# Transformer layer with forget-biased attention, windowed pooling and a gated output

A Trainium2 kernel in raw Bass, and a series of changes to it. Each change is traced through the code, then its result is given.

The kernel gives each engine its own instruction stream and orders the streams with counting semaphores. Every projection is a sum of three matmuls over high and low parts. It fills one half of `pj` at a time; `pj_ready` counts the filled halves and `pj_free` the released ones. DMA brings a weight chunk into `w_raw`, ScalarE copies its high part into `w_h` and adds to `w_hi_done`, and GpSimd subtracts to get `w_l` and adds to `w_lo_done`. For each pair of heads, `attend` runs 19 steps on TensorE, ScalarE and VectorE. Those steps interleave scores, softmax, transposes and value products with pieces of the next job's projection, and the last phase normalises the result, adds the residual and applies a sigmoid gate.

## The inputs

The reference program's inputs, by name, type and shape:

~~~text
x: float32 [1, 1024, 1024]
p: float32 [1, 1, 1024, 256]
norm_pre: float32 [1, 1024]
norm_post: float32 [1, 1024]
w_in: float32 [1, 1024, 6160]
b_f: float32 [1, 16]
w_pool: float32 [1, 4, 256, 256]
pool_scale: float32 [1, 1024]
w_out: float32 [1, 2048, 1024]
w_pg: float32 [1, 1024, 1024]
w_pe: float32 [1, 256, 1024]
~~~

## The kernel

This version passes the check below. Parts that the changes do not touch are left out, as marked.

~~~python
from contextlib import ExitStack
import concourse.bass as bass
from concourse import mybir
F32 = mybir.dt.float32
F32R = mybir.dt.float32r
BF16 = mybir.dt.bfloat16
ACT = mybir.ActivationFunctionType
ALU = mybir.AluOpType
P = 128
D = 1024
S = 1024
KB = D // P
TB = S // P
HALF = 512
HEADS = 16
DH = 64
PAIRS = HEADS // 2
WINDOWS = (2, 4, 8, 16)
GROUPS = len(WINDOWS)
PAD = max(WINDOWS)
PLE = 256
PB = PLE // P
EPS = 1e-6
SCALE = DH ** -0.5
MASKED = -1e30
COL_Q, COL_K, COL_V, COL_Z = 0, D, 2 * D, 3 * D
COL_F = 4 * D
COL_U = COL_F + HEADS
COL_ZP = COL_U + D
JOB_PAIR = GROUPS
JOB_OUT_POOL = JOB_PAIR + PAIRS
JOB_OUT_ATTN = JOB_OUT_POOL + KB // 4
JOB_PG = JOB_OUT_ATTN + KB // 4
def first_half(job):
    return 2 + 8 * job
TILES = 2 * TB
STEPS = TILES + 3
QUADS = {}
# ... lines 39 to 41 left out
NQUADS = 2 + len(QUADS)
PLAN = [2, 2, 2, 1, 1, 1, 2, 2, 2, 2, 1, 2, 1, 1, 2, 2, 2, 2, 2]
PLAN_LATE = [1, 2, 2, 2, 1, 1, 2, 2, 2, 2, 1, 2, 1, 1, 2, 2, 2, 2, 2]
for _plan in (PLAN, PLAN_LATE):
    assert len(_plan) == STEPS and sum(_plan) == 4 * 2 * (KB // 2)
def quad_first(n):
    return (n - 2, 1) in QUADS
def pieces(plan, n):
    at = sum(plan[:n])
    return [(i // 8, i // 4 % 2, 2 * (i % 4)) for i in range(at, at + plan[n])]
FIRST_UNITS = ((0, 0), (1, 0), (0, 1), (1, 1))
def mix_blocks(n):
    at = 4 * (n + 1)
    return [divmod(i, KB) for i in range(at, min(at + 4, 2 * KB))]
def quad_blocks(n, q):
    return range(4 * q, min(4 * q + 4, n % TB + 1))
def hymba_kernel(nc, x, p, norm_pre, norm_post, w_in, b_f, w_pool, pool_scale, w_out, w_pg, w_pe, ramp, out):
    with ExitStack() as ctx:
        def sem(name):
            return ctx.enter_context(nc.semaphore(name))
        def psum(name, shape):
            return ctx.enter_context(nc.psum_tensor(name, shape, F32))
# ... lines 64 to 73 left out
        def sb(name, shape, dt=F32):
            t, place[0] = at(name, shape, dt, place[0])
            return t
# ... lines 77 to 86 left out
        mask_b = sb("mask_b", [P, P], BF16)
        ones = sb("ones", [P, P])
        gpost = sb("gpost", [P, KB])
        pscale = sb("pscale", [P, KB])
        ramp_sb = sb("ramp_sb", [P, GROUPS, PAD])
        bf_sb = sb("bf_sb", [HEADS, 1])
        ssq = sb("ssq", [P, TB])
        rms = sb("rms", [P, TB])
        rinv = sb("rinv", [P, TB])
        eps_sb = sb("eps_sb", [P, 1])
        wait_sb = sb("wait_sb", [P, 1])
        wait_act = sb("wait_act", [P, 1])
        wait_pool = sb("wait_pool", [P, 2])
        neg_max = sb("neg_max", [P, 3])
        den = sb("den", [P, 3])
        rden = sb("rden", [P, 3])
        pv_tmp = sb("pv_tmp", [P, 2, 2 * P])
        pe_raw = sb("pe_raw", [P, 2, PB, P])
        pe_h = sb("pe_h", [P, 2, PB, P], F32R)
        pe_l = sb("pe_l", [P, 2, PB, P], F32R)
        region = place[0]
        q_st, k_st = [], []
        for i in range(2):
            q_st.append(sb(f"q_st{i}", [P, 2, S], F32R))
            k_st.append(sb(f"k_st{i}", [P, 2, S], F32R))
# ... lines 112 to 139 left out
        mix_dram = nc.dram_tensor("mix_scratch", [2 * KB, P, S], F32).ap()
        c8_dram = nc.dram_tensor("c8_scratch", [HEADS, S], F32).ap()
# ... lines 142 to 227 left out
        def f32(t):
            return t.bitcast(F32)
        def half(h):
            return slice(h * HALF, (h + 1) * HALF)
        def chunk_col(job, c, pool):
            if pool:
                return job * 256 + ((COL_U if c < 2 else COL_ZP) + P * (c % 2))
            return job * P + (COL_Z, COL_Q, COL_K, COL_V)[c]
# ... lines 236 to 238 left out
            def load_w(slot, src, split):
                if split is not None:
                    sp.wait_ge(w_lo_done, split)
                sp.dma_start(w_raw[:, slot], src.rearrange("(k p) c -> p k c", p=P)).then_inc(raw_in[slot], 16)
            def load_in(job, c, pool):
                m = (job if pool else job + GROUPS) * 4 + (1 + c)
                split = m - 1 if pool else None if c == 1 else m if c == 0 else m - 1
                load_w((1 + c) % 2, w_in[0, :, bass.ds(chunk_col(job, c, pool), P)], split)
            def load_out(j):
                rows = slice(D, 2 * D) if j < KB else slice(0, D)
                load_w((1 + j) % 2, w_out[0, rows, (j % KB) * P:(j % KB + 1) * P], 4 * JOB_OUT_POOL + j)
            def load_pg(db, par):
                load_w((1 + par) % 2, w_pg[0, :, bass.ds(db * P, P)], db + 4 * JOB_PG)
# ... lines 252 to 263 left out
            def load_wp(g):
                sp.dma_start(wp_raw, w_pool[0, bass.ds(g, 1)].rearrange("g (c p) n -> p (g c) n", p=P)).then_inc(wp_in, 16)
# ... lines 266 to 292 left out
            def load_cb(pair, hd):
                sp.dma_start(cb[:, hd], c8_dram[bass.ds(pair * 2 + hd, 1), :].broadcast_to([P, S]))\
                  .then_inc(cb_in[hd], 16)
# ... lines 296 to 337 left out
            def load_p(i):
                sp.dma_start(p_raw[:], p[0, 0, i * HALF:(i + 1) * HALF].rearrange("(b t) c -> t b c", t=P)).then_inc(p_in, 16)
            def load_pe(db, par):
                sp.dma_start(pe_raw[:, par], w_pe[0, :, bass.ds(db * P, P)].rearrange("(k p) c -> p k c", p=P))\
                  .then_inc(pe_in[par], 16)
# ... lines 343 to 358 left out
            def store_out(u, db, h, b):
                sp.wait_ge(ost_done, u + 1)
                sp.dma_start(out[0, half(h), bass.ds(db * P, P)].rearrange("(b t) c -> t b c", t=P),
                             gate[:, 1, half(b)].rearrange("p (b c) -> p b c", c=P)).then_inc(out_stored[b], 16)
            def gate_loads(db, par):
                load_pg(db + 2, par)
                sp.wait_ge(pe_lo, db + 1)
                load_pe(db + 2, par)
# ... lines 367 to 380 left out
        def _(pe):
            def three(bank, a_h, a_l, b_h, b_l, start, stop, done=None):
                pe.matmul(bank, a_h, b_h, start=start, stop=False)
                pe.matmul(bank, a_h, b_l, start=False, stop=False)
                last = pe.matmul(bank, a_l, b_h, start=False, stop=stop)
                if done is not None:
                    last.then_inc(done, 1)
            def project_f(h, k0, k1):
                for k in range(k0, k1):
                    three(pj[0:HEADS, h], w_h[:, 0, k, 0:HEADS], w_l[:, 0, k, 0:HEADS], hn_h[:, k, half(h)],
                          hn_l[:, k, half(h)], k == 0, k == KB - 1, pj_ready if k == KB - 1 else None)
            def project(slot, h, k0, k1, moving):
                m_h, m_l = moving
                for k in range(k0, k1):
                    three(pj[:, h], w_h[:, slot, k], w_l[:, slot, k], m_h[:, k, half(h)], m_l[:, k, half(h)],
                          k == 0, k == KB - 1, pj_ready if k == KB - 1 else None)
            def piece(job, c, h, k0, k1, moving=(hn_h, hn_l)):
                if k0 == 0:
                    if h == 0:
                        pe.wait_ge(w_lo_done, job * 4 + (c + 2))
                    pe.wait_ge(pj_free, job * 8 + (2 * c + h + 1))
                project((1 + c) % 2, h, k0, k1, moving)
            def transpose_quad(dst, blocks):
                for n, b in enumerate(blocks):
                    last = pe.transpose(dst[:, n, :], b, ident[:])
                return last
# ... lines 407 to 416 left out
            for i in range(TB):
                turn_x(i)
                if i > TB // 2:
                    if i == TB // 2 + 1:
                        pe.wait_ge(w_lo_done, 1)
                        pe.wait_ge(xt_lo, TB)
                    k = 2 * (i - TB // 2 - 1)
# ... lines 424 to 427 left out
            def linear(g):
                pe.wait_ge(pooled, g * 2 + 2)
                pe.wait_ge(wp_lo, g + 1)
                for dc in range(2):
                    for h in range(2):
                        for c in range(2):
                            three(ps_bank[:, 2 * dc + h], wp_h[:, c, dc * P:(dc + 1) * P], wp_l[:, c, dc * P:(dc + 1) * P],
                                  pooled_h[:, c, half(h)], pooled_l[:, c, half(h)], c == 0, c == 1, lin_ready if c else None)
            def job(j):
                for c in range(4):
                    for h in range(2):
                        piece(j, c, h, 0, KB)
# ... lines 440 to 446 left out
            def scores(pair, par, n):
                hd, i = divmod(n, TB)
                t = slice(i * P, (i + 1) * P)
                if i == 0:
                    pe.wait_ge(ksw_in[hd], pair * 32 + 32)
                if n >= 2:
                    pe.wait_ge(s_shifted, pair * TILES + (n - 1))
                width = (i + 1) * P
                for c0 in range(0, width, HALF):
                    c1 = min(c0 + HALF, width)
                    diagonal = c1 == width
                    pe.matmul(ps[:, n % 2, c0:c1], q_st[par][:, hd, t], k_st[par][:, hd, c0:c1], start=True, stop=False)
                    pe.matmul(ps[:, n % 2, c0:c1], q_st[par][:, hd, t], k_sw[:, hd, c0:c1], start=False, stop=not diagonal)
                    if diagonal:
                        pe.matmul(ps[:, n % 2, c1 - P:c1], ident_b[:], mask_b[:], start=False, stop=True)\
                          .then_inc(s_ready, 1)
            def turn(pair, n, q):
                at_ = pair * NQUADS + QUADS[(n, q)]
                pe.wait_ge(p_ready, pair * TILES + (n + 1))
                pe.wait_ge(t_lo, at_)
                transpose_quad(pt, [e_sb[:, n % 3, b * P:(b + 1) * P] for b in quad_blocks(n, q)]).then_inc(t_ready, 1)
            def turn_v(pair, q):
                if q == 0:
                    pe.wait_ge(pj_free, pair * 8 + (2 + 8 * GROUPS + 8))
                else:
                    pe.wait_ge(t_lo, pair * NQUADS + q)
                transpose_quad(pt, [vT[:, b * P:(b + 1) * P] for b in range(4 * q, 4 * q + 4)]).then_inc(t_ready, 1)
            def values(pair, G):
                hd, g = divmod(G, TB // 2)
                last_quad = QUADS[(2 * G + 1, 1 if 2 * g + 1 >= 4 else 0)]
                pe.wait_ge(t_lo, pair * NQUADS + (last_quad + 1))
                if G >= 1:
                    pe.wait_ge(pv_added, pair * 8 + G)
                top = 2 * g + 1
                for b in range(top + 1):
                    c0 = P if b == top else 0
                    pe.matmul(pv[:, G % 2, c0:], v_s[:, b, hd], pt_h[G % 2][:, b, c0:], start=(b == 0), stop=False)
                    last = pe.matmul(pv[:, G % 2, c0:], v_s[:, b, hd], pt_l[G % 2][:, b, c0:], start=False, stop=(b == top))
                last.then_inc(pv_ready, 1)
            def attend(pair, par, plan, last=False):
                for n in range(STEPS):
                    fill = pieces(plan, n)
                    def filler():
                        if fill:
                            c, h, k0 = fill.pop(0)
                            if last and c == 0:
                                pe.wait_ge(mix_lo_even, h * (KB // 2) + k0 // 2 + 1)
                                pe.wait_ge(mix_lo_odd, h * (KB // 2) + k0 // 2 + 1)
                            piece(pair + (JOB_PAIR + 1), c, h, k0, k0 + 2)
                    if quad_first(n):
                        turn(pair, n - 2, 0)
                    if n < TILES:
                        if n == 0:
                            pe.wait_ge(pj_free, pair * 8 + (first_half(JOB_PAIR) + 6))
                        scores(pair, par, n)
                    if 3 <= n < TILES + 2 and not quad_first(n):
                        turn(pair, n - 2, 0)
                    filler()
                    if n == 0:
                        filler()
                    if n < 2:
                        turn_v(pair, n)
                    elif n == 2:
                        turn(pair, 0, 0)
                    elif quad_first(n):
                        turn(pair, n - 2, 1)
                    elif n == STEPS - 1:
                        values(pair, (n - 4) // 2)
                    while fill:
                        filler()
                    if n >= 4 and n % 2 == 0 and n < STEPS - 1:
                        values(pair, (n - 4) // 2)
# ... lines 519 to 537 left out
            def sum_squares(h):
                pe.wait_ge(sq_summed, 2 * KB - 1 + h)
                for i in range(4 * h, 4 * h + 4):
                    last = pe.matmul(pj[:, h, i:i + 1], gate[:, 1, i * P:(i + 1) * P], ones[:, 0:1], start=True, stop=True)
                last.then_inc(ssum_ready, 1)
            def spread(h):
                pe.wait_ge(diag_done, h + 1)
# ... lines 545 to 563 left out
            piece(JOB_PG - 1, 3, 1, KB - 1, KB, attn)
            def embed(db, par, h, done=None):
                bank = ps_bank[:, 2 * par + h]
                if h == 0:
# ... lines 568 to 575 left out
            sum_squares(1)
            def gate_half(slot, h, b, first=False, done=None, k0=0, k1=KB):
                for k in range(k0, k1):
                    if first:
# ... lines 580 to 588 left out
            for u, (db, h) in enumerate(FIRST_UNITS):
                if u < 2:
                    pe.wait_ge(w_lo_done, 4 * JOB_PG + 2 + db)
                else:
                    pe.wait_ge(sig_done, u - 1)
# ... lines 594 to 601 left out
            with pe.Fori(1, KB // 2) as a:
                for par in range(2):
                    for h in range(2):
                        u = a * 4 + (2 * par + h)
                        if h == 0:
                            pe.wait_ge(w_lo_done, a * 2 + (4 * JOB_PG + 2 + par))
                        pe.wait_ge(sig_done, u - 1)
                        gate_half((1 + par) % 2, h, h)
# ... lines 610 to 615 left out
        def _(act):
            def split_hi(slot, loads):
                act.wait_ge(raw_in[slot], loads * 16)
                act.activation(w_h[:, slot], w_raw[:, slot], ACT.Copy).then_inc(w_hi_done, 1)
            def split_next(job, c):
                act.wait_ge(pj_ready, job * 8 + (2 * c + 2))
                split_hi(c % 2, job * 2 + (c // 2 + 2))
            def x_quads(i):
# ... lines 624 to 630 left out
            for i in range(TB):
# ... lines 632 to 637 left out
                if i == 4:
                    act.wait_ge(raw_in[0], 16)
                    act.activation(w_h[:, 0, :, 0:HEADS], w_raw[:, 0, :, 0:HEADS], ACT.Copy).then_inc(w_hi_done, 1)
            x_quads(TB - 2)
            x_quads(TB - 1)
            split_hi(1, 1)
            act.wait_ge(pj_free, 2)
            act.activation(gate[0:HEADS, 1], gate[0:HEADS, 0], ACT.Abs).then_inc(f_act, 1)
            act.wait_ge(f_act, 1)
            act.activation(gate[0:HEADS, 1], gate[0:HEADS, 1], ACT.Exp, scale=-1.0).then_inc(f_act, 1)
            act.wait_ge(f_act, 2)
            act.activation(gate[0:HEADS, 1], gate[0:HEADS, 1], ACT.Ln, bias=1.0).then_inc(f_act, 1)
            def z_half(job, c, h, dst):
                act.wait_ge(pj_ready, job * 8 + (3 + 2 * c + h))
                act.activation(dst, pj[:, h], ACT.Tanh, scale=0.5).then_inc(z_tanh, 1)
            def pool_job(g, first=False):
# ... lines 654 to 668 left out
            with act.Fori(1, GROUPS) as g:
                pool_job(g)
            def evacuate(pair, par, stored, c, h):
                if c == 0 and h == 0:
                    act.wait_ge(gate_stored[par], stored * 16)
                if c == 0:
                    z_half(pair + JOB_PAIR, c, h, gate[:, par, half(h)])
                elif c < 3:
                    act.wait_ge(pj_ready, pair * 8 + (first_half(JOB_PAIR) + 1 + 2 * c + h))
                    for hd in range(2):
                        rows = slice(DH * hd, DH * hd + DH)
                        act.activation((q_st, k_st)[c - 1][par][rows, hd, half(h)], pj[rows, h], ACT.Copy).then_inc(pj_hi, 1)
            for c in range(4):
                split_next(GROUPS, c)
                for h in range(2):
                    evacuate(0, 0, GROUPS, c, h)
            def quad_hi(pair, n, q):
                act.wait_ge(t_ready, pair * NQUADS + (QUADS[(n, q)] + 1))
                G = n // 2
                if G >= 2 and n % 2 == 0 and q == 0:
                    act.wait_ge(pv_ready, pair * 8 + (G - 1))
                bs = quad_blocks(n, q)
                act.activation(pt_h[G % 2][:, bs[0]:bs[-1] + 1, (n % 2) * P:(n % 2 + 1) * P], pt[:, 0:len(bs)], ACT.Copy)\
                   .then_inc(t_hi, 1)
# ... lines 693 to 701 left out
            def v_copy(pair, G):
                hd = G // 4
                act.wait_ge(pv_ready, pair * 8 + (G + 1))
                if G >= 2:
                    act.wait_ge(attn_gated, pair * 8 + (G - 1))
                act.activation(pv_tmp[DH * hd:DH * hd + DH, G % 2], pv[DH * (1 - hd):DH * (1 - hd) + DH, G % 2], ACT.Copy)\
                   .then_inc(pv_copied, 1)
            def mix_high_pool(y, h):
                act.wait_ge(mix_in[h][y], 16)
                act.activation(hn_h[:, y, half(h)], hn_l_raw[:, y, half(h)], ACT.Copy).then_inc(mix_hi, 1)
            def mix_high_attn(y):
# ... lines 713 to 715 left out
                else:
                    act.wait_ge(mix_in[0][y], 32)
                    act.activation(at_h[:, y], at_l_raw[:, y], ACT.Copy).then_inc(mix_hi, 1)
            def out_copy_pool(c, h, job):
                act.wait_ge(pj_ready, first_half(job) + 2 * c + h + 1)
                act.activation(mixed[:, 4 * (job - JOB_OUT_POOL) + c, half(h)], pj[:, h], ACT.Copy).then_inc(pj_free, 1)
            def attend(pair, nxt, par, stored, plan, last=False):
                def finished(n):
                    for c, h, k0 in pieces(plan, n) if n >= 0 else []:
                        if k0 == KB - 2:
                            if last:
                                out_copy_pool(c, h, JOB_OUT_POOL)
                            else:
                                evacuate(nxt, 1 - par, stored, c, h)
                for n in range(STEPS):
                    fill = pieces(plan, n)
                    if 3 <= n < TILES + 2:
                        quad_hi(pair, n - 2, 0)
                    if n >= 5 and n % 2:
                        v_copy(pair, (n - 5) // 2)
                    finished(n - 1)
                    if quad_first(n):
                        quad_hi(pair, n - 2, 1)
                    if n < TILES:
                        exps(pair, n)
                    if n < 2:
                        v_hi(pair, n)
                    elif n == 2:
                        quad_hi(pair, 0, 0)
                    for h, y in mix_blocks(n) if last else []:
                        mix_high_pool(y, h)
                    for c, h, k0 in fill:
                        if (h, k0) == (0, 0):
                            split_next(pair + (JOB_PAIR + 1), c)
                v_copy(pair, (STEPS - 5) // 2)
                finished(STEPS - 1)
            with act.Fori(0, 3) as a:
                attend(a * 2, a * 2 + 1, 0, a + GROUPS, PLAN)
                attend(a * 2 + 1, a * 2 + 2, 1, a + (GROUPS + 1), PLAN)
            attend(PAIRS - 2, PAIRS - 1, 0, 3 + GROUPS, PLAN)
            for h, y in mix_blocks(-1):
                mix_high_pool(y, h)
            attend(PAIRS - 1, None, 1, None, PLAN_LATE, True)
            for c in range(4):
                split_next(JOB_OUT_POOL + 1, c)
                for y in range(3 * c, min(3 * c + 3, KB)):
                    mix_high_attn(y)
                for h in range(2):
                    out_copy_pool(c, h, JOB_OUT_POOL + 1)
            def turned_again(a, c):
                for q in range(2):
                    act.wait_ge(xr_t, a * 8 + (2 * c + q + 1))
                    act.activation(xT[:, 4 * q:4 * q + 4, bass.ds(a * HALF + c * P, P)],
                                   ps_bank[:, 2 * (c % 2) + q].rearrange("p (b t) -> p b t", t=P), ACT.Copy)\
                       .then_inc(xr_done, 1)
                if c in (1, 2):
# ... lines 772 to 774 left out
            def split_pg(par, loads):
                split_hi((1 + par) % 2, loads)
            def pe_part(par, loads):
                act.wait_ge(pe_in[par], loads * 16)
                act.activation(pe_h[:, par], pe_raw[:, par], ACT.Copy).then_inc(pe_hi, 1)
# ... lines 780 to 785 left out
            def root(h):
                act.wait_ge(ssum_ready, h + 1)
                act.activation(rms[:, 4 * h:4 * h + 4], pj[:, h, 4 * h:4 * h + 4], ACT.Sqrt, bias=eps_sb[:], scale=1.0 / D)\
                   .then_inc(rr_done, 1)
            act.activation(wait_act[:], eps_sb[:], ACT.Sqrt)
            root(0)
            def h_high(n):
                h, k = divmod(n, KB)
                act.wait_ge(h_added, n + 1)
                act.activation(at_h[:, k, half(h)], mixed[:, k, half(h)], ACT.Copy).then_inc(h_hi, 1)
# ... lines 796 to 798 left out
                    act.wait_ge(oT_t, u - 1)
                act.activation(gate[:, 0, half(b)], pj[:, b], ACT.Sigmoid).then_inc(sig_done, 1)
            def out_copy(u, b, first=False):
                act.wait_ge(oT_t, u + 1)
                if not first:
                    act.wait_ge(out_stored[b], u * 8 - 8 * b)
                act.activation(gate[:, 1, half(b)].rearrange("p (b c) -> p b c", c=P), (pt[:], pv_bank)[b], ACT.Copy)\
                   .then_inc(ost_done, 1)
            for n in range(2 * KB):
                if n == 1:
                    act.wait_ge(pj_ready, first_half(JOB_PG))
                    split_pg(1, 2 * JOB_PG + 2)
                if n == 5:
                    root(1)
                h_high(n)
                if n == 8:
                    sigmoid(0, 0, True)
                if n == 12:
                    sigmoid(1, 1, True)
            sigmoid(2, 0)
            split_pg(0, 2 * JOB_PG + 2)
            pe_part(0, 2)
            out_copy(0, 0, True)
            sigmoid(3, 1)
            split_pg(1, 2 * JOB_PG + 3)
# ... lines 824 to 841 left out
        def _(pool):
            pool.memset(ident[:], 0.0).then_inc(consts, 1)
            pool.memset(ident_b[:], 0.0).then_inc(consts, 1)
            pool.memset(mask_b[:], 0.0).then_inc(consts, 1)
            pool.memset(ones[:], 1.0).then_inc(consts, 1)
            pool.wait_ge(consts, 4)
            for t in (ident, ident_b):
# ... lines 849 to 852 left out
            def lo(slot, m):
                pool.wait_ge(w_hi_done, m + 1)
                pool.tensor_tensor(w_l[:, slot], w_raw[:, slot], f32(w_h[:, slot]), ALU.subtract).then_inc(w_lo_done, 1)
            pool.wait_ge(g_in, 16)
            for i in range(1, TB, 2):
                pool.wait_ge(x_in[i], 16)
                pool.tensor_tensor(xg[:, i // 2], x_all[:, i], g_pre, ALU.mult).then_inc(xg_done, 1)
                if i == 5:
                    pool.wait_ge(w_hi_done, 1)
                    f_cols = (slice(None), 0, slice(None), slice(0, HEADS))
                    pool.tensor_tensor(w_l[f_cols], w_raw[f_cols], f32(w_h[f_cols]), ALU.subtract).then_inc(w_lo_done, 1)
            lo(1, 1)
            def job_lo(j, c):
                lo(c % 2, j * 4 + (c + 2))
            def pool_job(g):
                job_lo(g, 0)
                pool.wait_ge(wp_hi, g + 1)
                pool.tensor_tensor(wp_l, wp_raw, f32(wp_h), ALU.subtract).then_inc(wp_lo, 1)
                for c in range(1, 4):
                    job_lo(g, c)
            with pool.Fori(0, GROUPS) as g:
                pool_job(g)
            def swap_k(par, hd):
                pool.dma_start(k_sw[DH:P, hd], k_st[par][0:DH, hd]).then_inc(ksw_in[hd], 16)
                pool.dma_start(k_sw[0:DH, hd], k_st[par][DH:P, hd]).then_inc(ksw_in[hd], 16)
            def pair_weights(pair, par):
                for c in range(4):
                    job_lo(pair + (JOB_PAIR + 1), c)
                pool.wait_ge(pj_free, pair * 8 + (first_half(JOB_PAIR + 1) + 6))
                pool.wait_ge(s_ready, pair * TILES + TB)
                pool.tensor_tensor(wait_pool[:, 0:1], ones[:, 0:1], ones[:, 0:1], ALU.subtract)
                swap_k(1 - par, 0)
                pool.wait_ge(s_ready, pair * TILES + TILES)
                pool.tensor_tensor(wait_pool[:, 1:2], ones[:, 0:1], ones[:, 0:1], ALU.subtract)
                swap_k(1 - par, 1)
            for c in range(4):
                job_lo(JOB_PAIR, c)
            pool.wait_ge(pj_free, first_half(JOB_PAIR) + 6)
            swap_k(0, 0)
            swap_k(0, 1)
            with pool.Fori(0, 3) as a:
                pair_weights(a * 2, 0)
                pair_weights(a * 2 + 1, 1)
            pair_weights(PAIRS - 2, 0)
            def mix_low_attn(y):
                pool.wait_ge(mix_hi, 2 * KB + y + 1)
                pool.tensor_tensor(at_l[:, y], at_l_raw[:, y], f32(at_h[:, y]), ALU.subtract).then_inc(mix_lo_even, 1)
            for h in range(2):
                for y in range(0, KB, 2):
                    pool.wait_ge(mix_hi, KB * h + y + 1)
                    pool.tensor_tensor(hn_l[:, y, half(h)], hn_l_raw[:, y, half(h)], f32(hn_h[:, y, half(h)]), ALU.subtract)\
                        .then_inc(mix_lo_even, 1)
            for c in range(4):
                job_lo(JOB_OUT_POOL, c)
            for c in range(4):
                job_lo(JOB_OUT_POOL + 1, c)
                for y in range(3 * c, min(3 * c + 3, KB)):
                    if y % 2 == 0:
                        mix_low_attn(y)
            def pe_low(par, db):
                pool.wait_ge(pe_hi, db + 1)
                pool.tensor_tensor(pe_l[:, par], pe_raw[:, par], f32(pe_h[:, par]), ALU.subtract).then_inc(pe_lo, 1)
            pe_low(0, 0)
            pe_low(1, 1)
            with pool.Fori(JOB_OUT_ATTN, JOB_PG) as j:
                for c in range(4):
# ... lines 919 to 930 left out
        def _(dve):
            def x_quads(i):
                for q in range(2):
# ... lines 934 to 936 left out
                    dve.tensor_tensor(hn_l[:, 4 * q:4 * q + 4, cols], ps_bank[:, r % 4].rearrange("p (b t) -> p b t", t=P),
                                      f32(hn_h[:, 4 * q:4 * q + 4, cols]), ALU.subtract).then_inc(xt_lo, 1)
            dve.memset(eps_sb[:], EPS).then_inc(eps_set, 1)
            for i in range(TB):
# ... lines 941 to 957 left out
            for h in range(2):
                dve.wait_ge(pj_ready, h + 1)
                if h == 0:
                    dve.wait_ge(ssq_done, TB)
                dve.tensor_scalar(gate[0:HEADS, 0, half(h)], pj[0:HEADS, h], bf_sb[:], -1.0, ALU.add, ALU.mult)\
                   .then_inc(pj_free, 1)
            dve.memset(e_sb[:, 1, 0:PAD], 0.0).then_inc(f_steps, 1)
            dve.wait_ge(f_act, 3)
# ... lines 966 to 973 left out
            def z_half(dst, h, index):
                dve.wait_ge(z_tanh, index + 1)
                dve.scalar_tensor_tensor(out=dst, in0=dst, scalar=1.0, in1=pj[:, h], op0=ALU.add, op1=ALU.mult)\
                   .then_inc(pj_free, 1)
            def gate_linear(g):
                dve.wait_ge(pj_free, 8 * g + 10)
                if g == 0:
                    dve.wait_ge(pscale_half, 1)
                for dc in range(2):
                    for h in range(2):
                        n = 4 * g + 2 * dc + h
                        dve.wait_ge(lin_ready, n + 1)
                        dve.scalar_tensor_tensor(out=gate[:, dc, half(h)], in0=ps_bank[:, 2 * dc + h],
                                                 scalar=pscale[:, 2 * g + dc:2 * g + dc + 1], in1=gate[:, dc, half(h)],
                                                 op0=ALU.mult, op1=ALU.mult).then_inc(lin_gated, 1)
            steps = [0]
            def then(ins):
                ins.then_inc(pool_steps, 1)
                steps[0] += 1
            def pool_window(g, c):
                w = WINDOWS[g]
                u, sums, win = e_sb[:, 0, 0:S], e_sb[:, 1], e_sb[:, 2, 0:S]
                dve.wait_ge(pj_free, 8 * g + 4 + 2 * c)
                if (g, c) == (0, 0):
                    dve.wait_ge(f_steps, 1)
                then(dve.tensor_tensor_scan(sums[:, PAD:], ones[:, 0:1].broadcast_to([P, S]), u, 0.0, ALU.mult, ALU.add))
                dve.wait_ge(pool_steps, steps[0])
                then(dve.tensor_tensor(win, sums[:, PAD:], sums[:, PAD - w:PAD - w + S], ALU.subtract))
                dve.wait_ge(pool_steps, steps[0])
                then(dve.tensor_tensor(win[:, 0:PAD], win[:, 0:PAD], ramp_sb[:, g], ALU.mult))
                dve.wait_ge(pool_steps, steps[0])
                then(dve.scalar_tensor_tensor(out=win, in0=win, scalar=1.0 / w, in1=u, op0=ALU.mult, op1=ALU.subtract))
                dve.wait_ge(pool_steps, steps[0])
                if g > 0:
                    dve.wait_ge(lin_ready, 4 * g)
                then(dve.tensor_copy(pooled_h[:, c], win))
                dve.wait_ge(pool_steps, steps[0])
                dve.tensor_tensor(pooled_l[:, c], win, f32(pooled_h[:, c]), ALU.subtract).then_inc(pooled, 1)
            for g in range(GROUPS):
                if g:
                    gate_linear(g - 1)
                for c in range(4):
                    for h in range(2):
                        if c < 2:
                            dve.wait_ge(pj_ready, 8 * g + 3 + 2 * c + h)
                            dve.tensor_copy(e_sb[:, 0, half(h)], pj[:, h]).then_inc(pj_free, 1)
                        else:
                            z_half(gate[:, c - 2, half(h)], h, 4 * g + 2 * (c - 2) + h)
                    if c < 2:
                        pool_window(g, c)
            gate_linear(GROUPS - 1)
            def evacuate(pair, par, c, h):
                if c == 0:
                    z_half(gate[:, par, half(h)], h, pair * 2 + (4 * GROUPS + h))
                elif c < 3:
                    st = (q_st, k_st)[c - 1][par]
                    for hd in range(2):
                        rows, other = slice(DH * hd, DH * hd + DH), slice(DH * (1 - hd), DH * (1 - hd) + DH)
                        dve.wait_ge(pj_hi, pair * 8 + (4 * c + 2 * h + hd - 3))
                        low = dve.tensor_tensor(st[other, hd, half(h)], pj[rows, h], f32(st[rows, hd, half(h)]), ALU.subtract)
                    low.then_inc(pj_free, 1)
                else:
                    dve.wait_ge(pj_ready, pair * 8 + (8 * GROUPS + 9 + h))
                    dve.tensor_copy(vT[:, half(h)], pj[:, h]).then_inc(pj_free, 1)
            dve.wait_ge(c8_stored, 16)
            for c in range(4):
                for h in range(2):
                    evacuate(0, 0, c, h)
            def wait_scores(pair, n):
                if n % TB == 0:
                    dve.wait_ge(cb_in[n // TB], pair * 16 + 16)
                dve.wait_ge(s_ready, pair * TILES + (n + 1))
                dve.memset(wait_sb[:], 0.0)
# ... lines 1047 to 1057 left out
            def quad_lo(pair, n, q):
                G, bs = n // 2, quad_blocks(n, q)
                at_ = (slice(None), slice(bs[0], bs[-1] + 1), slice((n % 2) * P, (n % 2 + 1) * P))
                dve.wait_ge(t_hi, pair * NQUADS + (QUADS[(n, q)] + 1))
                dve.tensor_tensor(pt_l[G % 2][at_], pt[:, 0:len(bs)], f32(pt_h[G % 2][at_]), ALU.subtract)\
                   .then_inc(t_lo, 1)
            def v_lo(pair, q):
                dve.wait_ge(t_hi, pair * NQUADS + (q + 1))
                dve.tensor_tensor(v_s[:, 4 * q:4 * q + 4, :, DH:P], pt[:].rearrange("p b (h d) -> p b h d", h=2),
                                  f32(v_s[:, 4 * q:4 * q + 4, :, 0:DH]), ALU.subtract).then_inc(t_lo, 1)
            def add_and_gate(pair, par, G):
                hd = G // 4
                rows = slice(DH * hd, DH * hd + DH)
                cols = slice((G % 4) * 2 * P, (G % 4 + 1) * 2 * P)
                dve.wait_ge(pv_copied, pair * 8 + (G + 1))
                dve.tensor_tensor(pv_tmp[rows, G % 2], pv[rows, G % 2], pv_tmp[rows, G % 2], ALU.add).then_inc(pv_added, 1)
                dve.wait_ge(pv_added, pair * 8 + (G + 1))
                dve.tensor_tensor(gate[rows, par, cols], gate[rows, par, cols], pv_tmp[rows, G % 2], ALU.mult)\
                   .then_inc(attn_gated, 1)
            def mix_low_pool(y, h):
                dve.wait_ge(mix_hi, KB * h + y + 1)
                dve.tensor_tensor(hn_l[:, y, half(h)], hn_l_raw[:, y, half(h)], f32(hn_h[:, y, half(h)]), ALU.subtract)\
                   .then_inc(mix_lo_odd, 1)
            def mix_low_attn(y):
                dve.wait_ge(mix_hi, 2 * KB + y + 1)
                src = gate[:, 1] if y == KB - 1 else at_l_raw[:, y]
                dve.tensor_tensor(at_l[:, y], src, f32(at_h[:, y]), ALU.subtract).then_inc(mix_lo_odd, 1)
            def attend(pair, nxt, par, plan, last=False):
                def finished(n):
                    done = [(c, h) for c, h, k0 in pieces(plan, n) if k0 == KB - 2] if n >= 0 and not last else []
                    for c, h in done:
                        evacuate(nxt, 1 - par, c, h)
                    return done
                for n in range(STEPS):
                    if quad_first(n):
                        quad_lo(pair, n - 2, 0)
                    if n < TILES:
                        wait_scores(pair, n)
                        shift(pair, n)
                    if 3 <= n < TILES + 2 and not quad_first(n):
                        quad_lo(pair, n - 2, 0)
                    turn = n >= 5 and n % 2
                    if not finished(n - 1) and turn:
                        add_and_gate(pair, par, (n - 5) // 2)
                        turn = False
                    if quad_first(n):
                        quad_lo(pair, n - 2, 1)
                    if n < TILES:
                        normalise(pair, n)
                    if n < 2:
                        v_lo(pair, n)
                    elif n == 2:
                        quad_lo(pair, 0, 0)
                    if turn:
                        add_and_gate(pair, par, (n - 5) // 2)
                    for h, y in mix_blocks(n) if last else []:
                        if y % 2:
                            mix_low_pool(y, h)
                add_and_gate(pair, par, (STEPS - 5) // 2)
                finished(STEPS - 1)
            with dve.Fori(0, 3) as a:
                attend(a * 2, a * 2 + 1, 0, PLAN)
                attend(a * 2 + 1, a * 2 + 2, 1, PLAN)
            attend(PAIRS - 2, PAIRS - 1, 0, PLAN)
            for h, y in mix_blocks(-1):
                if y % 2:
                    mix_low_pool(y, h)
            attend(PAIRS - 1, None, 1, PLAN_LATE, True)
            for y in range(1, KB, 2):
                mix_low_attn(y)
            dve.wait_ge(mix_lo_odd, KB + KB // 2)
            dve.memset(gate[:, 1], 0.0).then_inc(sum_zeroed, 1)
            dve.wait_ge(sum_zeroed, 1)
            dve.wait_ge(pj_free, first_half(JOB_OUT_ATTN))
            def p_low(c, a):
                dve.wait_ge(p_hi, a * 2 + c)
# ... lines 1134 to 1137 left out
            def out_half(a, c, h):
                n = a * 8 + (2 * c + h)
                m = mixed[:, bass.ds(a * 4 + c, 1), half(h)].rearrange("p a s -> p (a s)")
                dve.wait_ge(pj_ready, n + (first_half(JOB_OUT_ATTN) + 1))
                dve.tensor_tensor(m, pj[:, h], m, ALU.add).then_inc(pj_free, 1)
                dve.wait_ge(pj_free, n + (first_half(JOB_OUT_ATTN) + 1))
                dve.tensor_tensor(vT[:, half(h)], m, m, ALU.mult).then_inc(squared, 1)
                dve.wait_ge(squared, n + 1)
                dve.tensor_tensor(gate[:, 1, half(h)], gate[:, 1, half(h)], vT[:, half(h)], ALU.add)\
                   .then_inc(sq_summed, 1)
# ... lines 1148 to 1158 left out
            def inverse(h):
                dve.wait_ge(rr_done, h + 1)
                dve.reciprocal(rinv[:, 4 * h:4 * h + 4], rms[:, 4 * h:4 * h + 4]).then_inc(rr_inv, 1)
                dve.wait_ge(rr_inv, h + 1)
                for i in range(4 * h, 4 * h + 4):
                    last = dve.tensor_scalar(gate[:, 0, i * P:(i + 1) * P], ident[:], rinv[:, i:i + 1], None, ALU.mult)
                last.then_inc(diag_done, 1)
            def scale(n):
                h, k = divmod(n, KB)
                if k == 0:
                    dve.wait_ge(rr_spread, h + 1)
                dve.scalar_tensor_tensor(out=mixed[:, k, half(h)], in0=mixed[:, k, half(h)], scalar=gpost[:, k:k + 1],
                                         in1=(pt[:], pv_bank)[h].rearrange("p b t -> p (b t)"),
                                         op0=ALU.mult, op1=ALU.mult).then_inc(h_scaled, 1)
            def h_low(n):
                h, k = divmod(n, KB)
                dve.wait_ge(h_hi, n + 1)
                dve.tensor_tensor(at_l[:, k, half(h)], mixed[:, k, half(h)], f32(at_h[:, k, half(h)]), ALU.subtract)\
                   .then_inc(h_lo, 1)
            inverse(0)
            for n in range(2 * KB + 2):
                if n < 2 * KB:
                    scale(n)
                if n >= 2:
                    h_low(n - 2)
                if n == 3:
                    out_half(KB // 4 - 1, 3, 1)
                if n == 6:
                    inverse(1)
            def finish(u, db, par, h, b):
                g = gate[:, 0, half(b)]
                dve.wait_ge(sig_done, u + 1)
                dve.tensor_tensor(g, ps_bank[:, 2 * par + h], g, ALU.mult).then_inc(gp_mul, 1)
                dve.wait_ge(gp_mul, u + 1)
                dve.tensor_tensor(g, g, mixed[:, bass.ds(db, 1), half(h)].rearrange("p a s -> p (a s)"), ALU.add)\
                   .then_inc(oT_done, 1)
            for u, (db, h) in enumerate(FIRST_UNITS):
                finish(u, db, db, h, u % 2)
            with dve.Fori(1, KB // 2) as a:
                for par in range(2):
                    for h in range(2):
                        finish(a * 4 + (2 * par + h), a * 2 + par, par, h, h)
_INS = ["x", "p", "norm_pre", "norm_post", "w_in", "b_f", "w_pool", "pool_scale", "w_out", "w_pg", "w_pe"]
def kernel(**inputs):
# ... lines 1203 to 1208 left out
    for name in _INS:
        a = np.ascontiguousarray(inputs[name])
        arrays[f"in_{name}"] = a
        args.append(nc.dram_tensor(f"in_{name}", a.shape, mb.dt.from_np(a.dtype), kind="ExternalInput").ap())
# ... lines 1213 to 1216 left out
    args.append(nc.dram_tensor("in_ramp", ramp.shape, mb.dt.float32, kind="ExternalInput").ap())
    args.append(nc.dram_tensor("out_0", (1, 1024, 1024), mb.dt.float32, kind="ExternalOutput").ap())
# ... lines 1219 to 1222 left out
~~~

## The check

Each version is built for the chip and then run in the instruction-level simulator with its race detector on. The run must end, and the outputs must be finite and agree with the reference within bounds. A version can fail by a data race (a PSUM bank conflict among them), a semaphore race, a deadlock, NaN or inf, wrong values, a read of memory that it has not written, or a refusal by the build. The simulator fills memory that was never written with NaN and refuses most reads of bytes that still belong to an earlier tile.

## Change 1, to the kernel above

~~~diff
--- before.py
+++ after.py
@@ -1084,10 +1084,7 @@
                 dve.tensor_tensor(at_l[:, y], src, f32(at_h[:, y]), ALU.subtract).then_inc(mix_lo_odd, 1)
             def attend(pair, nxt, par, plan, last=False):
                 def finished(n):
-                    done = [(c, h) for c, h, k0 in pieces(plan, n) if k0 == KB - 2] if n >= 0 and not last else []
-                    for c, h in done:
-                        evacuate(nxt, 1 - par, c, h)
-                    return done
+                    return [(c, h) for c, h, k0 in pieces(plan, n) if k0 == KB - 2] if n >= 0 and not last else []
                 for n in range(STEPS):
                     if quad_first(n):
                         quad_lo(pair, n - 2, 0)
~~~

The change makes `finished` in the Vector engine's `attend` only return the halves that ended, without calling `evacuate` on them. Two things are to be checked: whether `pj_free` still receives every increment that TensorE's `piece` and `attend` wait for, and whether `add_and_gate` still runs exactly once for each `G` in the order that `pv_added` and `attn_gated` count.

VectorE raises `pj_free` for two f halves, for four pool jobs of eight halves, and for the eight calls `evacuate(0, 0, c, h)`: 2 + 32 + 8 = 42. Ahead of pair 0's first `scores`, `attend` waits for `first_half(JOB_PAIR) + 6`, which is 40, and is served. `piece` for job 5 waits for 41 and 42 in chunk 0, and for 5 * 8 + 3 = 43 at chunk 1, half 0. `attend` on VectorE now calls no `evacuate`, so the count stays at 42.

`add_and_gate` stands under `if not finished(n - 1) and turn:` and under the later `if turn:`, and the first clears `turn`. Odd `n` from 5 to 17 give `G` 0 to 6 once each, and the line after the loop gives 7. This place holds.

With `PLAN`, chunk 1 begins in step 5. TensorE stops there, before step 6 issues `turn(pair, 4, 0)`. ScalarE's `quad_hi(pair, 4, 0)` waits on `t_ready` for that turn. ScalarE's own `pj_free` increments, in `out_copy_pool`, come in the last pair at the earliest. TensorE and ScalarE wait for each other: a deadlock.

Verdict: it deadlocks.

Result: the version deadlocked.

~~~text
DeadlockException: Deadlock detected!
simulate(): machine quiescent with 19 timeline(s) still parked — deadlock:
  Core 0: PE waits for ACT, ACT waits for PE.
  The program has branches, so an instruction said to be still to come may never run.
  Core 0: PE is stuck at I-1558 (Matmult, kernel.py:383): pj_free (Sem159) is 42 and must be >= 43. ACT I-5783 (Activation, kernel.py:721) would add 1, but comes 351 instructions after I-5110, where ACT is stuck; 31 more instructions would add to it.
  Core 0: ACT is stuck at I-5
~~~

## Change 2, to the kernel above

~~~diff
--- before.py
+++ after.py
@@ -96,7 +96,7 @@
         eps_sb = sb("eps_sb", [P, 1])
         wait_sb = sb("wait_sb", [P, 1])
         wait_act = sb("wait_act", [P, 1])
-        wait_pool = sb("wait_pool", [P, 2])
+        wait_pool = sb("wait_pool", [P, 3])
         neg_max = sb("neg_max", [P, 3])
         den = sb("den", [P, 3])
         rden = sb("rden", [P, 3])
@@ -744,9 +744,6 @@
                         quad_hi(pair, 0, 0)
                     for h, y in mix_blocks(n) if last else []:
                         mix_high_pool(y, h)
-                    for c, h, k0 in fill:
-                        if (h, k0) == (0, 0):
-                            split_next(pair + (JOB_PAIR + 1), c)
                 v_copy(pair, (STEPS - 5) // 2)
                 finished(STEPS - 1)
             with act.Fori(0, 3) as a:
@@ -756,6 +753,7 @@
             for h, y in mix_blocks(-1):
                 mix_high_pool(y, h)
             attend(PAIRS - 1, None, 1, None, PLAN_LATE, True)
+            act.wait_ge(w_lo_done, 4 * (JOB_OUT_POOL + 1) + 2)
             for c in range(4):
                 split_next(JOB_OUT_POOL + 1, c)
                 for y in range(3 * c, min(3 * c + 3, KB)):
@@ -875,9 +873,15 @@
             def swap_k(par, hd):
                 pool.dma_start(k_sw[DH:P, hd], k_st[par][0:DH, hd]).then_inc(ksw_in[hd], 16)
                 pool.dma_start(k_sw[0:DH, hd], k_st[par][DH:P, hd]).then_inc(ksw_in[hd], 16)
+            def job_split(job, c):
+                pool.wait_ge(pj_ready, job * 8 + (2 * c + 2))
+                pool.wait_ge(raw_in[c % 2], job * 32 + (16 * (c // 2) + 32))
+                pool.tensor_tensor(wait_pool[:, 2:3], ones[:, 0:1], ones[:, 0:1], ALU.subtract)
+                pool.tensor_copy(w_h[:, c % 2], w_raw[:, c % 2]).then_inc(w_hi_done, 1)
+                job_lo(job, c)
             def pair_weights(pair, par):
                 for c in range(4):
-                    job_lo(pair + (JOB_PAIR + 1), c)
+                    job_split(pair + (JOB_PAIR + 1), c)
                 pool.wait_ge(pj_free, pair * 8 + (first_half(JOB_PAIR + 1) + 6))
                 pool.wait_ge(s_ready, pair * TILES + TB)
                 pool.tensor_tensor(wait_pool[:, 0:1], ones[:, 0:1], ones[:, 0:1], ALU.subtract)
@@ -903,7 +907,7 @@
                     pool.tensor_tensor(hn_l[:, y, half(h)], hn_l_raw[:, y, half(h)], f32(hn_h[:, y, half(h)]), ALU.subtract)\
                         .then_inc(mix_lo_even, 1)
             for c in range(4):
-                job_lo(JOB_OUT_POOL, c)
+                job_split(JOB_OUT_POOL, c)
             for c in range(4):
                 job_lo(JOB_OUT_POOL + 1, c)
                 for y in range(3 * c, min(3 * c + 3, KB)):
@@ -1022,12 +1026,12 @@
                     if c < 2:
                         pool_window(g, c)
             gate_linear(GROUPS - 1)
-            def evacuate(pair, par, c, h):
+            def evacuate(pair, par, c, h, heads=(0, 1)):
                 if c == 0:
                     z_half(gate[:, par, half(h)], h, pair * 2 + (4 * GROUPS + h))
                 elif c < 3:
                     st = (q_st, k_st)[c - 1][par]
-                    for hd in range(2):
+                    for hd in heads:
                         rows, other = slice(DH * hd, DH * hd + DH), slice(DH * (1 - hd), DH * (1 - hd) + DH)
                         dve.wait_ge(pj_hi, pair * 8 + (4 * c + 2 * h + hd - 3))
                         low = dve.tensor_tensor(st[other, hd, half(h)], pj[rows, h], f32(st[rows, hd, half(h)]), ALU.subtract)
~~~

The change moves the high split of the attention-phase weights from `split_next` on ScalarE to a new `job_split` on GpSimd, and gives `evacuate` a defaulted `heads` argument. Two things are to be checked: whether increments of `w_hi_done` from the two engines stay in the order that `lo` counts, and whether `job_split` overwrites `w_h` only after its last readers and after `w_raw` has landed.

`job_lo(JOB_PAIR, 3)` on GpSimd waits for `w_hi_done` at 22, the count that ScalarE's `split_next(GROUPS, 3)` completes, and the first `job_split` stands behind it. Jobs 5 to 12 add 8 * 4 = 32 on GpSimd, ending at 54, and each `lo` waits for the copy just ahead of it. ScalarE resumes behind `act.wait_ge(w_lo_done, 4 * (JOB_OUT_POOL + 1) + 2)`, which is 54. Only the subtract of job 12, chunk index 3, brings `w_lo_done` there, and it follows the wait for 54. So ScalarE's increment to 55 comes after every GpSimd wait for a count up to 54.

`job_split` waits for `pj_ready` at `job * 8 + (2 * c + 2)`. With two f halves counted first, that means chunk `c - 1` has ended, and `piece` read that chunk from slot `c % 2`. TensorE had waited for its `w_lo_done`, so the old subtract is over too. The `raw_in` threshold equals `(job * 2 + c // 2 + 2) * 16`, which `split_next` used. The overwrite is ordered on both counts, and `heads=(0, 1)` leaves `evacuate` as it was.

Verdict: it passes the check.

Result: the version passed the check.

## Change 3, to the kernel above

~~~diff
--- before.py
+++ after.py
@@ -485,14 +485,17 @@
                 last.then_inc(pv_ready, 1)
             def attend(pair, par, plan, last=False):
                 for n in range(STEPS):
-                    fill = pieces(plan, n)
+                    fill = [(c, h, k, k + 2) for c, h, k in pieces(plan, n)]
+                    if quad_first(n):
+                        ahead = 2 if n % 2 else 3
+                        fill = [(c, h, k, k + 1) for c, h, k0, k1 in fill for k in (k0, k0 + 1)]
                     def filler():
                         if fill:
-                            c, h, k0 = fill.pop(0)
+                            c, h, k0, k1 = fill.pop(0)
                             if last and c == 0:
                                 pe.wait_ge(mix_lo_even, h * (KB // 2) + k0 // 2 + 1)
                                 pe.wait_ge(mix_lo_odd, h * (KB // 2) + k0 // 2 + 1)
-                            piece(pair + (JOB_PAIR + 1), c, h, k0, k0 + 2)
+                            piece(pair + (JOB_PAIR + 1), c, h, k0, k1)
                     if quad_first(n):
                         turn(pair, n - 2, 0)
                     if n < TILES:
@@ -808,7 +811,7 @@
                 if n == 1:
                     act.wait_ge(pj_ready, first_half(JOB_PG))
                     split_pg(1, 2 * JOB_PG + 2)
-                if n == 5:
+                if n == 4:
                     root(1)
                 h_high(n)
                 if n == 8:
@@ -1181,9 +1184,9 @@
                     scale(n)
                 if n >= 2:
                     h_low(n - 2)
-                if n == 3:
+                if n == 2:
                     out_half(KB // 4 - 1, 3, 1)
-                if n == 6:
+                if n == 5:
                     inverse(1)
             def finish(u, db, par, h, b):
                 g = gate[:, 0, half(b)]
~~~

The change cuts the filler matmuls of `quad_first` steps into single `k` blocks and moves `out_half`, `root(1)` and `inverse(1)` one iteration earlier. Two things are to be checked: whether the single-block calls of `piece` keep the waits, accumulation flags and `pj_ready` counts of each half, and whether the moved calls leave no cycle among the waits on `h_hi`, `ssum_ready` and `rr_done`.

`piece` waits only under `if k0 == 0:`, and `project` sets `start` at `k == 0` and `stop` and `pj_ready` at `k == KB - 1`. The comprehension turns a pair of blocks into `k0` and `k0 + 1`, in order. So block 0 alone meets the waits and block 7 alone adds to `pj_ready`, once per half. `filler` pops from the front and `while fill:` empties the list. In the last pair `k0 // 2` is the same for both blocks of a pair, so the two mix waits still cover each block.

`root(1)` at `n == 4` needs `ssum_ready` 2. `sum_squares(1)` gives it once `sq_summed` is 16, which takes the last `out_half`. On VectorE that call stands behind `h_low(0)`, which needs `h_hi` 1 from `h_high(0)`. Its `pj_ready` count, 15 + 115 = 130, is one ScalarE itself awaits at `n == 1`. `inverse(1)` at `n == 5` stands behind `h_low(3)`, which needs `h_hi` 4, and `h_high(3)` precedes `root(1)`. `root(1)` then raises `rr_done` to 2. No wait points back.

Verdict: it passes the check.

Result: the version passed the check.

## Change 4, on top of change 2

~~~diff
--- before.py
+++ after.py
@@ -96,7 +96,7 @@
         eps_sb = sb("eps_sb", [P, 1])
         wait_sb = sb("wait_sb", [P, 1])
         wait_act = sb("wait_act", [P, 1])
-        wait_pool = sb("wait_pool", [P, 3])
+        wait_pool = sb("wait_pool", [P, 2])
         neg_max = sb("neg_max", [P, 3])
         den = sb("den", [P, 3])
         rden = sb("rden", [P, 3])
@@ -753,7 +753,6 @@
             for h, y in mix_blocks(-1):
                 mix_high_pool(y, h)
             attend(PAIRS - 1, None, 1, None, PLAN_LATE, True)
-            act.wait_ge(w_lo_done, 4 * (JOB_OUT_POOL + 1) + 2)
             for c in range(4):
                 split_next(JOB_OUT_POOL + 1, c)
                 for y in range(3 * c, min(3 * c + 3, KB)):
@@ -876,7 +875,6 @@
             def job_split(job, c):
                 pool.wait_ge(pj_ready, job * 8 + (2 * c + 2))
                 pool.wait_ge(raw_in[c % 2], job * 32 + (16 * (c // 2) + 32))
-                pool.tensor_tensor(wait_pool[:, 2:3], ones[:, 0:1], ones[:, 0:1], ALU.subtract)
                 pool.tensor_copy(w_h[:, c % 2], w_raw[:, c % 2]).then_inc(w_hi_done, 1)
                 job_lo(job, c)
             def pair_weights(pair, par):
@@ -1035,7 +1033,8 @@
                         rows, other = slice(DH * hd, DH * hd + DH), slice(DH * (1 - hd), DH * (1 - hd) + DH)
                         dve.wait_ge(pj_hi, pair * 8 + (4 * c + 2 * h + hd - 3))
                         low = dve.tensor_tensor(st[other, hd, half(h)], pj[rows, h], f32(st[rows, hd, half(h)]), ALU.subtract)
-                    low.then_inc(pj_free, 1)
+                    if 1 in heads:
+                        low.then_inc(pj_free, 1)
                 else:
                     dve.wait_ge(pj_ready, pair * 8 + (8 * GROUPS + 9 + h))
                     dve.tensor_copy(vT[:, half(h)], pj[:, h]).then_inc(pj_free, 1)
@@ -1088,10 +1087,7 @@
                 dve.tensor_tensor(at_l[:, y], src, f32(at_h[:, y]), ALU.subtract).then_inc(mix_lo_odd, 1)
             def attend(pair, nxt, par, plan, last=False):
                 def finished(n):
-                    done = [(c, h) for c, h, k0 in pieces(plan, n) if k0 == KB - 2] if n >= 0 and not last else []
-                    for c, h in done:
-                        evacuate(nxt, 1 - par, c, h)
-                    return done
+                    return [(c, h) for c, h, k0 in pieces(plan, n) if k0 == KB - 2] if n >= 0 and not last else []
                 for n in range(STEPS):
                     if quad_first(n):
                         quad_lo(pair, n - 2, 0)
@@ -1101,6 +1097,8 @@
                     if 3 <= n < TILES + 2 and not quad_first(n):
                         quad_lo(pair, n - 2, 0)
                     turn = n >= 5 and n % 2
+                    for c, h in finished(n - 1):
+                        evacuate(nxt, 1 - par, c, h, (0,) if c in (1, 2) else (0, 1))
                     if not finished(n - 1) and turn:
                         add_and_gate(pair, par, (n - 5) // 2)
                         turn = False
@@ -1112,13 +1110,17 @@
                         v_lo(pair, n)
                     elif n == 2:
                         quad_lo(pair, 0, 0)
+                    for c, h in finished(n - 1):
+                        if c in (1, 2):
+                            evacuate(nxt, 1 - par, c, h, (1,))
                     if turn:
                         add_and_gate(pair, par, (n - 5) // 2)
                     for h, y in mix_blocks(n) if last else []:
                         if y % 2:
                             mix_low_pool(y, h)
                 add_and_gate(pair, par, (STEPS - 5) // 2)
-                finished(STEPS - 1)
+                for c, h in finished(STEPS - 1):
+                    evacuate(nxt, 1 - par, c, h)
             with dve.Fori(0, 3) as a:
                 attend(a * 2, a * 2 + 1, 0, PLAN)
                 attend(a * 2 + 1, a * 2 + 2, 1, PLAN)
~~~

The change drops ScalarE's `w_lo_done` wait and the `wait_pool` instruction in `job_split`, and splits the q and k evacuation by head within a step. Two things are to be checked: whether `pj_free` rises once per half, after both heads are read and before `piece` needs it, and whether `lo` for `JOB_OUT_POOL` can pass `w_hi_done` only after GpSimd's own `tensor_copy`.

For chunks 1 and 2 the first call passes `(0,)`, and `if 1 in heads:` keeps it from counting; the second passes `(1,)` and counts. Chunks 0 and 3 are evacuated by one call. So `pj_free` rises once per half, for chunks 1 and 2 on head 1's subtract. The Trainium skill's page "PSUM — Partial Sum Buffer" calls VectorE's queue strict FIFO, so head 0's subtract goes first. With `PLAN` the tightest reuse is chunk 1, half 0: it ends in step 7, is evacuated in step 8, and its bank is wanted in step 9. This place holds.

`lo` for job 12, chunk index 3, waits for `w_hi_done` at 4 * 12 + 6 = 54. GpSimd's `tensor_copy` just ahead makes one increment from 53. ScalarE's `split_next(JOB_OUT_POOL + 1, 0)` makes another, after `pj_ready` 106 and `raw_in[0]` 448. The matmuls behind 106 waited for `w_lo_done` 53, and `load_out(5)` also waits for 48 + 5 = 53. Nothing makes ScalarE wait for 54.

The two increments are therefore unordered. Either can satisfy the wait for 54, so passing it no longer shows that the copy ended: a semaphore race.

Verdict: it fails with a semaphore race.

Result: the version failed with a semaphore race.

~~~text
SemaphoreRace: Activation (I-5827) increments semaphore 153:w_hi_done from 54 to 55 and is not ordered after Pool (I-6463)'s wait for it >= 54, which can be met by Pool (I-6461) (incremented it to 54) and also by this update: on hardware the wait may pass after either.
~~~

## Change 5, on top of change 3

~~~diff
--- before.py
+++ after.py
@@ -504,8 +504,7 @@
                         scores(pair, par, n)
                     if 3 <= n < TILES + 2 and not quad_first(n):
                         turn(pair, n - 2, 0)
-                    filler()
-                    if n == 0:
+                    for _ in range(ahead if quad_first(n) else 2 if n == 0 else 1):
                         filler()
                     if n < 2:
                         turn_v(pair, n)
@@ -1184,9 +1183,9 @@
                     scale(n)
                 if n >= 2:
                     h_low(n - 2)
-                if n == 2:
+                if n == 3:
                     out_half(KB // 4 - 1, 3, 1)
-                if n == 5:
+                if n == 6:
                     inverse(1)
             def finish(u, db, par, h, b):
                 g = gate[:, 0, half(b)]
~~~

The change runs `ahead` fillers between the two turns of a `quad_first` step, and returns `out_half` and `inverse(1)` to iterations 3 and 6 while `root(1)` stays at 4. Two things are to be checked: whether every block of `fill` is still issued once and in order within its step, and whether `root(1)` can get `ssum_ready` without work that ScalarE issues after it.

`ahead` is read only when `quad_first(n)` is true, the branch that sets it; other steps keep two fillers at `n == 0` and one elsewhere. `filler` pops from the front and does nothing on an empty list, and `while fill:` issues the remainder. So each block goes out once, in order. Steps 6 to 9 and 14 to 17 have four blocks each. In odd steps only the first planned pair goes ahead. In even steps the third block is 4 (steps 6 and 8) or 6 (steps 14 and 16). No block with `k0 == 0` crosses the second turn, so the `pj_free` and `w_lo_done` waits stay where they were.

`root(1)` at `n == 4` needs `ssum_ready` 2, hence `sq_summed` 16, hence `out_half` at VectorE's `n == 3`. That call stands behind `h_low(1)`, which needs `h_hi` 2; ScalarE issues `h_high(1)` before `root(1)`. `inverse(1)` at `n == 6` stands behind `h_low(4)`, which needs `h_high(4)`. ScalarE issues that after `root(1)`, but `root(1)` does not wait for `inverse(1)`. The chain runs one way.

Verdict: it passes the check.

Result: the version passed the check.
